# A change to a kernel

A Trainium2 kernel in Tile. Each change is traced through the code before it is run; then its result is given, and at the end why.

## The inputs

From the reference program:

~~~python
D_MODEL = 2048
BATCH = 1
SEQ = 128
DEPTH = 1
DEC_BATCH = 1
DEC_SEQ = 128
PAST_LEN = 128
GRID_W = 64
HEAD_DIM = 128
A_HEADS = 8
A_KV_HEADS = 2
A_GROUP = A_HEADS // A_KV_HEADS
A_WINDOW = 128
BLOCK = 128
B_HEADS = 8
NA_ROWS_MAX = 8
NA_COLS = 16
D_FF = 4 * D_MODEL
ROPE_THETA = 10000.0
EPS = 1e-6
NEG = -1e30
Q_BLOCK = 128
A_Q = A_HEADS * HEAD_DIM
A_KV = A_KV_HEADS * HEAD_DIM
B_QKV = B_HEADS * HEAD_DIM
SPLIT_POINTS = (A_Q, A_Q + A_KV, A_Q + 2 * A_KV, A_Q + 2 * A_KV + B_QKV,
                A_Q + 2 * A_KV + 2 * B_QKV, A_Q + 2 * A_KV + 3 * B_QKV,
                A_Q + 2 * A_KV + 3 * B_QKV + D_MODEL)
IN_WIDTH = A_Q + 2 * A_KV + 3 * B_QKV + 2 * D_MODEL
SCALE = HEAD_DIM ** -0.5
kernel_name = "hybrid_dit_window_gqa_natten_prefix_step"
_drawn_inputs = setup_inputs
def setup_inputs(seed: int = 0) -> dict:
    key = jax.random.key(seed)
    ks = jax.random.split(key, 24)
    f32 = jnp.float32
    def nrm(k, shape, scale):
        return jax.random.normal(k, shape, f32) * scale
    return {
        "x_prompt": nrm(ks[0], (BATCH, SEQ, D_MODEL), 1.0),
        "x_sample": nrm(ks[1], (DEC_BATCH, DEC_SEQ, D_MODEL), 1.0),
        "cache_a_k": nrm(ks[2], (DEC_BATCH, DEPTH, PAST_LEN, A_KV_HEADS, HEAD_DIM), 1.0),
        "cache_a_v": nrm(ks[3], (DEC_BATCH, DEPTH, PAST_LEN, A_KV_HEADS, HEAD_DIM), 1.0),
        "cache_b_k": nrm(ks[4], (DEC_BATCH, DEPTH, PAST_LEN, B_HEADS, HEAD_DIM), 1.0),
        "cache_b_v": nrm(ks[5], (DEC_BATCH, DEPTH, PAST_LEN, B_HEADS, HEAD_DIM), 1.0),
        "c": nrm(ks[6], (DEC_BATCH, D_MODEL), 1.0),
        "c_ctx": nrm(ks[7], (D_MODEL,), 1.0),
        "norm1_w": 1.0 + nrm(ks[8], (DEPTH, D_MODEL), 0.01),
        "norm2_w": 1.0 + nrm(ks[9], (DEPTH, D_MODEL), 0.01),
        "w_ada": nrm(ks[10], (DEPTH, D_MODEL, 6 * D_MODEL), D_MODEL ** -0.5),
        "b_ada": nrm(ks[11], (DEPTH, 6 * D_MODEL), 0.01),
        "w_in": nrm(ks[12], (DEPTH, D_MODEL, IN_WIDTH), D_MODEL ** -0.5),
        "q_norm_a": 1.0 + nrm(ks[13], (DEPTH, HEAD_DIM), 0.01),
        "k_norm_a": 1.0 + nrm(ks[14], (DEPTH, HEAD_DIM), 0.01),
        "q_norm_b": 1.0 + nrm(ks[15], (DEPTH, HEAD_DIM), 0.01),
        "k_norm_b": 1.0 + nrm(ks[16], (DEPTH, HEAD_DIM), 0.01),
        "sink_a": nrm(ks[17], (DEPTH, A_HEADS), 0.5),
        "rpb_b": nrm(ks[18], (DEPTH, B_HEADS, 2 * NA_ROWS_MAX - 1, 2 * NA_COLS - 1), 0.1),
        "w_br_a": nrm(ks[19], (DEPTH, A_Q, D_MODEL), A_Q ** -0.5),
        "w_br_b": nrm(ks[20], (DEPTH, B_QKV, D_MODEL), B_QKV ** -0.5),
        "w_out": nrm(ks[21], (DEPTH, D_MODEL, D_MODEL), D_MODEL ** -0.5),
        "w_up": nrm(ks[22], (DEPTH, D_MODEL, D_FF), D_MODEL ** -0.5),
        "w_down": nrm(ks[23], (DEPTH, D_FF, D_MODEL), D_FF ** -0.5),
    }
def setup_inputs(seed=0):
    import zlib
    import numpy as np
    out = dict(_drawn_inputs(seed))
    spreads = {}
    factors = {'cache_a_k': 2.736,
     'norm1_w': 6.395,
     'norm2_w': 32.191,
     'b_ada': 3.235,
     'q_norm_a': 8.0,
     'k_norm_a': 5.731,
     'q_norm_b': 8.0,
     'k_norm_b': 5.521,
     'sink_a': 8.0,
     'rpb_b': 8.0,
     'cache_a_v': 8.0,
     'cache_b_k': 8.0,
     'cache_b_v': 8.0}
    for name, (base, spread) in spreads.items():
        noise = np.random.default_rng([zlib.crc32(name.encode()), seed]).standard_normal(out[name].shape)
        drawn = base * np.exp(spread * noise) if base else spread * noise
        out[name] = __import__('jax').numpy.asarray(drawn.astype(out[name].dtype))
    for name, factor in factors.items():
        out[name] = (out[name] * factor).astype(out[name].dtype)
    return out
~~~

## The kernel

This version passes the check below. Parts that the changes do not touch are left out, as marked.

~~~python
from contextlib import ExitStack
import numpy as np
import concourse.bass as bass
import concourse.tile as tile
from concourse import mybir
from concourse._compat import with_exitstack
from concourse.masks import make_identity
F32 = mybir.dt.float32
F32R = mybir.dt.float32r
BF16 = mybir.dt.bfloat16
AF = mybir.ActivationFunctionType
OP = mybir.AluOpType
AX = mybir.AxisListType
P = 128
D = 2048
KC = D // P
HD = 128
NH = 8
GRID_W = 64
NA_COLS = 16
DFF = 8192
EPS = 1e-6
NEG = -1e30
SCALE = HD ** -0.5
GEN = 48
JOB_GAP = 5
JOB_AT = (0, 1, 3, 6, 8)
POST_AT = {("kvA", 0): -3, ("qA", 0): 0, ("qA", 1): 3, ("kB", 0): 6, ("qB", 0): 9, ("kB", 1): 13, ("qB", 1): 17}
LA = 4
T_AT = (4, 4)
PREP_IN = (4, 6)
LA_OUT = {3: 3, 4: 2, 5: 2, 6: 2, 7: 2, 8: 2}
RL = 4
SS_AT = (56,60,64,68,136,140,146,150)
FB_DVE = 8
DOT_RATE = ((44, 0.5), (52, 1.15), (72, 0.6), (88, 1.4), (112, 1.0), (120, 1.45), (152, 0.95), (168, 1.1))
DOT_G2 = 8, 3.2
PIECES = [[2 * i, 2 * i + 1] for i in range(8)]
CHUNKS = [2, 2, 2, 4, 6]
ADA_AT = [None, 3, 11, 18, 23, 29, 34, 39]
XS_AT = {1: 6, 2: 15, 3: 26}
COL = {"qA": 0, "kvA": 1024, "qB": 1536, "kB": 2560, "vB": 3584, "gA": 4608, "gB": 6656}
@with_exitstack
def tile_hybrid_step(ctx: ExitStack, tc: tile.TileContext, a):
    nc = tc.nc
    ctx.enter_context(tc.manual_schedule())
    cp = ctx.enter_context(tc.tile_pool(name="consts", bufs=1))
    gp = ctx.enter_context(tc.tile_pool(name="gen", bufs=GEN))
    sp = ctx.enter_context(tc.tile_pool(name="small", bufs=6))
    pacc = ctx.enter_context(tc.tile_pool(name="pacc", bufs=4, space=bass.MemoryType.PSUM))
    paux = ctx.enter_context(tc.tile_pool(name="paux", bufs=4, space=bass.MemoryType.PSUM))
    act, dve, pe, pool, sync = nc.scalar, nc.vector, nc.tensor, nc.gpsimd, nc.sync
    def G(name, dt=F32):
        return gp.tile([P, 1024], dt, name=name, tag="g")
    def SM(n, name):
        return sp.tile([P, 32], F32, name=name, tag="s", bufs=14)[:, :n]
    def bank(name, pool_=None):
        return (pool_ or paux).tile([P, 512], F32, name=name, tag="b")
    def copy(out, in_):
        act.activation(out, in_, AF.Copy)
    def split(hi, lo, full):
        copy(hi, full)
        dve.tensor_tensor(lo, full, hi.bitcast(F32), op=OP.subtract)
    cols = cp.tile([P, 164], F32, name="cols")
    act.dma_start(cols, a["cols"])
    xnT = [G(f"xnT{g}").rearrange("p (k s t) -> p k s t", k=4, s=2) for g in range(4)]
    for g in range(4):
# ... lines 68 to 72 left out
    dve.memset(wm, 0.0)
    ps_warm = bank("ps_warm", pacc)
    def warm(n):
        for _ in range(n):
            pe.matmul(ps_warm, wm[:, 0:P], wm, start=True, stop=True)
    onef = cp.tile([P, P], F32, name="onef")
    dve.memset(onef, 1.0)
    pw = cp.tile([P, 64], F32, name="pw")
    pool.memset(pw, -0.5)
    cpad = cp.tile([P, KC, 32], F32, name="cpad")
    pool.memset(cpad, 0.0)
    ident = cp.tile([P, P], F32, name="ident")
    make_identity(nc, ident)
    inv = cp.tile([P, 1], F32, name="inv")
    pool.memset(inv, 1.0 / (32 * D))
    first = SM(1, "first")
    act.activation(first, pw[:, 0:1], AF.Sigmoid)
    def rsqrt(out, in_, add):
        n = in_.shape[-1]
        t = SM(n, "rs")
        pool.tensor_scalar(t, in_, add, None, op0=OP.add)
        pool.tensor_tensor(out, t, pw[:, :n], op=OP.pow)
    warm(9)
    ps_ss = bank("ps_ss")
    def square_x(g):
        sq = G("sq")
        full = xnT[g].rearrange("p k s t -> p (k s t)")
        act.activation(sq[:, 0:512], full[:, 0:512], AF.Square)
        dve.tensor_tensor(sq[:, 512:1024], full[:, 512:1024], full[:, 512:1024], op=OP.mult)
        for k in range(4):
            pe.matmul(ps_ss[32 * k:32 * k + 32, 0:256], onef[:, 0:32], sq[:, 256 * k:256 * k + 256],
                      start=g == 0, stop=g == 3, tile_position=(0, 32 * k))
    square_x(0)
    sg = SM(32, "sg")
    act.activation(sg, cols[:, 0:32], AF.Sigmoid)
    dve.tensor_tensor(cpad[:, :, 0:2].rearrange("p k s -> p s k"),
                      cols[:, 0:32].rearrange("p (s k) -> p s k", s=2),
# ... lines 110 to 114 left out
    rt = cp.tile([P, 512], F32, name="rt")
    rD, rB = rt[:, 0:256].rearrange("p (s t) -> p s t", s=2), rt[:, 256:512]
    def stat_tok():
        ss = sp.tile([P, 512], F32, name="ss", tag="S", bufs=2)[:, 0:256]
        copy(ss, ps_ss[:, 0:256])
        for s in range(2):
            pe.matmul(ps_ss[:, 256 + s:257 + s], ss[:, s * P:s * P + P], inv, start=True, stop=True)
        dve.tensor_scalar(r, ps_ss[:, 256:258], EPS, None, op0=OP.add)
        pool.tensor_tensor(r, r, pw[:, 0:2], op=OP.pow)
        for s in range(2):
            dve.tensor_scalar(rD[:, s, :], ident, r[:, s:s + 1], None, op0=OP.mult)
    def stat_all():
        ps_r = bank("ps_r")[:, 0:256]
        pe.matmul(ps_r, onef, rD.rearrange("p s t -> p (s t)"), start=True, stop=True)
        copy(rB, ps_r)
    def x_scale(g, k0=0, k1=4):
        v = xnT[g][:, k0:k1].rearrange("p k s t -> p k (s t)")
        dve.tensor_tensor(v, v, rB.unsqueeze(1).to_broadcast([P, k1 - k0, 256]), op=OP.mult)
    def wsrc(w, k0, c0):
        return w[k0 // 2, c0 // 512]
    wsteps = []
    cal = {}
    def at(i, fn):
        cal.setdefault(i, []).append(fn)
    pre = {}
    loads = []
    def load_at(i, fn):
        loads.append((i, len(loads), fn))
    def add_step(src, mm, key, half=0):
        st = {"half": half, "mm": mm, "key": key, "i": len(wsteps)}
        wsteps.append(st)
        def load():
            st["raw"] = G("raw")
            sync.dma_start(st["raw"], src)
        load_at(st["i"] - LA, load)
    def add_w(w, k0, c0, mm, key):
        for half in range(2):
            add_step(wsrc(w, k0 + 2 * half, c0), mm, key, half)
    def prep_hi(st):
        st["hi"] = G("wH", F32R)
        copy(st["hi"], st["raw"])
    def prep_lo(st, k):
        if k == 0:
            st["lo"] = G("wL", F32R)
        c = slice(512 * k, 512 * k + 512)
        dve.tensor_tensor(st["lo"][:, c], st["raw"][:, c], st["hi"].bitcast(F32)[:, c], op=OP.subtract)
    def prep(st):
        if "hi" not in st:
            prep_hi(st)
        if "lo" not in st:
            st["lo"] = G("wL", F32R)
            dve.tensor_tensor(st["lo"], st["raw"], st["hi"].bitcast(F32), op=OP.subtract)
        st.pop("raw")
        st["hl"] = tuple(st.pop(n).rearrange("p (k n) -> p k n", k=2) for n in ("hi", "lo"))
    prep_next = [0]
    def prep_to(end):
        while prep_next[0] < min(len(wsteps), end):
            prep(wsteps[prep_next[0]])
            prep_next[0] += 1
    la_at = {}
    def run():
        loads.sort(key=lambda x: x[:2])
        for st in wsteps:
            while loads and loads[0][0] <= st["i"] + RL:
                loads.pop(0)[2]()
            for j in sorted(j for j in pre if j <= st["i"]):
                for fn in pre.pop(j):
                    fn()
            prep_to(st["i"] + la_at.get(st["i"], LA) + 1)
            st["mm"](st)
            st["hl"] = None
            for fn in cal.pop(st["i"], []):
                fn()
    def mm3(acc, stat, st, first, last, order=(0, 1)):
        wh, wl = st["hl"]
        for k in range(2):
            kk = 2 * st["half"] + k
            for tb in order:
                sh, sl = stat(kk, tb)
                f, l = first and k == 0, last and k == 1
                pe.matmul(acc[tb], sh, wh[:, k, :], start=f, stop=False)
                pe.matmul(acc[tb], sh, wl[:, k, :], start=False, stop=False)
                pe.matmul(acc[tb], sl, wh[:, k, :], start=False, stop=l)
    def pair_load(box, nsub, fb):
        for q in range(4):
            box[fb, q] = G("araw")
            sync.dma_start(box[fb, q], a["w_pair"][nsub, fb][:, 1024 * q:1024 * q + 1024])
    def pair_mm_q(box, j, fb, q):
        if j == 0 and q == 0:
            box["ps"] = bank("ps_ada")
        raw = box.pop((fb, q)).rearrange("p (k n) -> p k n", k=4)
        for k in range(4):
            pe.matmul(box["ps"][32 * k:32 * k + 32, 256 * j:256 * j + 256], cpad[:, 4 * q + k, :], raw[:, k, :],
                      start=j == 0 and q == 0, stop=j == 1 and q == 3, tile_position=(0, 32 * k))
    def pair_mm(box, j, fb):
        for q in range(4):
            pair_mm_q(box, j, fb, q)
    def ada_evac(box, n=512):
        box["S"] = sp.tile([P, 512], F32, name="S", tag="S", bufs=2)
        copy(box["S"][:, 0:n], box.pop("ps")[:, 0:n])
    mod = {}
    def ada_cols(box, nsub, k0, nk):
        shT, scT = mod[nsub]
        ps = bank("ps_sel")
        for i in range(2 * nk):
            pe.transpose(ps[:, i * P:(i + 1) * P], box["S"][:, i * P:(i + 1) * P], ident)
        ks = slice(k0, k0 + nk)
        t = SM(4 * nk, "t")
        dve.tensor_reduce(t.rearrange("p (i m) -> p i m", m=2),
                          ps[:, 0:2 * nk * P].rearrange("p (i j m) -> p i m j", j=4, m=32)[:, :, 0:2, :],
                          axis=AX.X, op=OP.add)
        tv = t.rearrange("p (k w s) -> p w k s", w=2, s=2)
        for w, dst in ((1, scT), (0, shT)):
            b = baT[:, 3 * nsub + w, ks].unsqueeze(2).to_broadcast([P, nk, 2])
            dve.tensor_tensor(dst[:, ks, :], tv[:, w], b, op=OP.add)
        dve.scalar_tensor_tensor(scT[:, ks, :], scT[:, ks, :], 1.0,
                                 nwT[:, nsub, ks].unsqueeze(2).to_broadcast([P, nk, 2]), op0=OP.add, op1=OP.mult)
    for n in range(2):
        mod[n] = (cp.tile([P, KC, 2], F32, name=f"shT{n}"), cp.tile([P, KC, 2], F32, name=f"scT{n}"))
    hH, hL = [None] * 4, [None] * 4
    def make_h(k0, nk):
        shT, scT = mod[0]
        g = k0 // 4
        if k0 % 4 == 0:
            hH[g], hL[g] = (G(f"h{x}{g}", F32R).rearrange("p (k s t) -> p k s t", k=4, s=2) for x in "HL")
        for kk in range(k0, k0 + nk):
            for s in range(2):
                v = xnT[g][:, kk % 4, s, :]
                if s:
                    dve.tensor_scalar(v, v, scT[:, kk, s:s + 1], shT[:, kk, s:s + 1], op0=OP.mult, op1=OP.add)
                else:
                    act.activation(v, v, AF.Identity, scale=scT[:, kk, s:s + 1], bias=shT[:, kk, s:s + 1])
    def split_h(k0, nk):
        g, ks = k0 // 4, slice(k0 % 4, k0 % 4 + nk)
        split(hH[g][:, ks], hL[g][:, ks], xnT[g][:, ks])
    def h_stat(g):
        return lambda kk, tb: (hH[g][:, kk, tb, :], hL[g][:, kk, tb, :])
    w_in = a["w_in"]
    first_units = [("qA", 0), ("qA", 1), ("kvA", 0), ("qB", 0), ("qB", 1), ("kB", 0), ("kB", 1), ("vB", 0), ("vB", 1)]
    late_units = []
    nf = len(first_units)
    units = {}
    def start_steps(u, k0, nk):
        box = {}
        def mm(st, kt):
            if kt == 0:
                box["acc"] = [bank("acc", pacc) for _ in range(2)]
            acc = box["acc"]
            wh, wl = st["hl"]
            last = kt + 2 == nk
            for k in range(2):
                g, kg = divmod(k0 + kt + k, 4)
                for tb in range(2):
                    sh, sl = hH[g][:, kg, tb, :], hL[g][:, kg, tb, :]
                    pe.matmul(acc[tb], sh, wh[:, k, :], start=kt == 0 and k == 0, stop=False)
                    pe.matmul(acc[tb], sh, wl[:, k, :], start=False, stop=False)
                    pe.matmul(acc[tb], sl, wh[:, k, :], start=False, stop=last and k == 1)
            if not last:
                return
            if k0 == 0:
                units[u] = G(f"u_{u[0]}{u[1]}").rearrange("p (s n) -> p s n", s=2)
            for tb in range(2):
                if k0 == 0:
                    copy(units[u][:, tb, :], acc[tb])
                else:
                    dve.tensor_tensor(units[u][:, tb, :], units[u][:, tb, :], acc[tb], op=OP.add)
            box.clear()
        for kt in range(0, nk, 2):
            add_step(wsrc(w_in, k0 + kt, COL[u[0]] + 512 * u[1]), lambda st, kt=kt: mm(st, kt), u)
    def pre_at(i, fn):
        pre.setdefault(i, []).append(fn)
    def mod_pair(f):
        box, k0 = {}, 2 * f
# ... lines 288 to 310 left out
        at(i, lambda g=g: x_scale(g))
    k0 = 0
    for nk in CHUNKS:
        for u in first_units:
            start_steps(u, k0, nk)
        k0 += nk
    def unit(w, c0, ktiles, stat, evac, key, order="both"):
        box = {}
        n = len(ktiles)
        for j, k0 in enumerate(ktiles):
            def mm(st, j=j):
                if j == 0 and st["half"] == 0:
                    box["acc"] = [bank("acc", pacc) for _ in range(2)]
                mm3(box["acc"], stat(j), st, j == 0 and st["half"] == 0, j == n - 1 and st["half"] == 1)
                if j == n - 1 and st["half"] == 1:
                    evac(box["acc"])
            add_w(w, k0, c0, mm, key)
    def unit_raw(u):
        def evac(acc):
            units[u] = G(f"u_{u[0]}{u[1]}").rearrange("p (s n) -> p s n", s=2)
            for tb in range(2):
                copy(units[u][:, tb, :], acc[tb])
        return evac
# ... lines 334 to 337 left out
    def unit_gate(u):
        def evac(acc):
            gates[u] = G(f"g_{u[0]}{u[1]}").rearrange("p (s n) -> p s n", s=2)
            for tb in range(2):
                act.activation(gates[u][:, tb, :], acc[tb], AF.Sigmoid if u in direct else AF.Copy)
        return evac
    direct = {("gA", 2), ("gA", 3)}
    for u in [("gB", n) for n in range(4)] + [("gA", n) for n in range(4)]:
        unit(w_in, COL[u[0]] + 512 * u[1], [0, 4, 8, 12], h_stat, unit_gate(u), u)
    def end_of(key):
        return max(st["i"] for st in wsteps if st["key"] == key)
    K2 = {}
    def load_consts():
        rc = G("rope")[:, 0:256].rearrange("p (a b c) -> p a b c", a=2, b=4)
        sync.dma_start(rc.rearrange("p a b c -> p (a b c)"), a["rope"])
        wb = cp.tile([P, 3, HD], F32, name="wb")
# ... lines 354 to 365 left out
        sk = cp.tile([P, 2, NH], F32, name="sink")
# ... lines 367 to 392 left out
    T = {}
    qk = {}
    def qk_stat(u, nh):
        raw = units[u]
        sq = G("sq").rearrange("p (s h d) -> p s h d", s=2, d=HD)[:, :, 0:nh, :]
        for s in range(2):
            act.activation(sq[:, s].rearrange("p h d -> p (h d)"), raw[:, s, 0:nh * HD], AF.Square)
        ssq, r = SM(2 * nh, "ssq"), SM(2 * nh, "rq")
        dve.tensor_reduce(ssq.rearrange("p (s h) -> p s h", s=2), sq, axis=AX.X, op=OP.add)
        rsqrt(r, ssq, HD * EPS)
        qk[u] = sq, r
    def qk_apply(u, nh):
        name, raw = u[0], units[u]
# ... lines 406 to 441 left out
    def v_out(u):
        pool.dma_start(a["new_b_v"][0, 0, :, 4 * u[1]:4 * u[1] + 4, :].rearrange("t h d -> t (h d)"), units[u][:, 0, :])
# ... lines 444 to 448 left out
        at(i, lambda u=u, nh=nh: qk_stat(u, nh))
# ... lines 450 to 455 left out
        st = {}
        nb = 1 + s
        nk = P * nb
        def kT(h, b):
            if mix == "A":
                return T["kvA", 0][:, s, g, :] if b == 0 else K2["kTcA"][:, g, :]
            return T["kB", g][:, s, h, :] if b == 0 else K2["kTcB"][:, 4 * g + h, :]
        def v(h, b):
            if mix == "A":
                return units["kvA", 0][:, s, 256 + g * P:256 + (g + 1) * P] if b == 0 else K2["ca"][:, 1, g, :]
            return units["vB", g][:, s, h * P:(h + 1) * P] if b == 0 else K2["cbv"][:, 4 * g + h, :]
        def scores():
            q = T["q" + mix, g]
            st["S"] = []
            for i in range(nb):
                st["S"].append(bank("ps_S"))
            hb = 4 // nb
            for h in range(4):
                for b in range(nb):
                    o = ((h % hb) * nb + b) * P
                    pe.matmul(st["S"][h // hb][:, o:o + P], q[:, s, h, :], kT(h, b), start=True, stop=True)
# ... lines 477 to 506 left out
        def normalise():
            den, prob = st["den"], st["P"]
            if mix == "A":
                dve.tensor_tensor(den, den, st["es"], op=OP.add)
            rd = SM(4, "rd")
            dve.reciprocal(rd, den)
            dve.tensor_tensor(prob[:, :, 0:nk], prob[:, :, 0:nk], rd.unsqueeze(2).to_broadcast([P, 4, nk]), op=OP.mult)
        def probs_T():
            st["PT"] = G("probT").rearrange("p (b h q) -> p b h q", b=2, h=4)
            for b in range(nb):
                ps = bank("ps_PT")
                for h in range(4):
                    pe.transpose(ps[:, h * P:(h + 1) * P], st["P"][:, h, b * P:(b + 1) * P], ident)
                copy(st["PT"][:, b].rearrange("p h q -> p (h q)"), ps)
# ... lines 521 to 543 left out
    def sigmoids():
        for u in gates:
            if u not in direct:
                t = gates[u].rearrange("p s n -> p (s n)")
                act.activation(t, t, AF.Sigmoid)
# ... lines 549 to 552 left out
    mt = {}
    def tT(src, hi, lo):
        for s in range(2):
            ps = bank("ps_T")
            for k in range(4):
                pe.transpose(ps[:, k * P:(k + 1) * P], src[:, s, k * P:(k + 1) * P], ident)
            psv = ps.rearrange("p (k t) -> p k t", k=4)
            copy(hi[:, :, s, :], psv)
            dve.tensor_tensor(lo[:, :, s, :], psv, hi[:, :, s, :].bitcast(F32), op=OP.subtract)
    def HL(name):
        return [G(name + x, F32R).rearrange("p (k s t) -> p k s t", k=4, s=2) for x in "HL"]
    def br_unit(n):
        def evac_a(acc):
            for s in range(2):
                dve.tensor_tensor(gates["gA", n][:, s, :], gates["gA", n][:, s, :], acc[s], op=OP.mult)
        def evac_b(acc):
            gb = gates.pop(("gB", n))
            ga = gates.pop(("gA", n))
            for s in range(2):
                dve.tensor_tensor(gb[:, s, :], gb[:, s, :], acc[s], op=OP.mult)
                dve.tensor_tensor(ga[:, s, :], ga[:, s, :], gb[:, s, :], op=OP.add)
            mt[n] = ga
        def stat(mix):
            return lambda j: (lambda kk, tb: (oH[mix, j][:, kk, tb, :], oL[mix, j][:, kk, tb, :]))
        unit(a["w_br_a"], 512 * n, [0, 4], stat("A"), evac_a, ("ya", n))
        unit(a["w_br_b"], 512 * n, [0, 4], stat("B"), evac_b, ("yb", n))
        def trans():
            mH[n], mL[n] = HL(f"m{n}")
            tT(mt.pop(n), mH[n], mL[n])
# ... lines 582 to 588 left out
    def load_x(n):
        x1[n] = G(f"x1_{n}").rearrange("p (s n) -> p s n", s=2)
        for s in range(2):
            sync.dma_start(x1[n][:, s, :], xin[s][:, n * 512:(n + 1) * 512])
    ssq2 = cp.tile([P, 2, 4], F32, name="ssq2")
    def resid(which, acc, n, s):
        t = sp.tile([P, 512], F32, name="t", tag="S", bufs=2)
        dve.tensor_tensor(t, gbc[which, n][:, s, :], acc, op=OP.mult)
        dve.tensor_tensor(x1[n][:, s, :], x1[n][:, s, :], t, op=OP.add)
    def square_sum(n, s):
        t = sp.tile([P, 512], F32, name="t", tag="S", bufs=2)
        act.activation(t, x1[n][:, s, :], AF.Square, accum_out=ssq2[:, s, n:n + 1])
    def m_stat(j):
        return lambda kk, tb: (mH[j][:, kk, tb, :], mL[j][:, kk, tb, :])
# ... lines 603 to 605 left out
    def out_unit(n):
        def evac(acc):
            for s in range(2):
                resid("g1", acc[s], n, s)
                square_sum(n, s)
        unit(a["w_out"], 512 * n, [0, 4, 8, 12], m_stat, evac, ("out", n))
    def split_unit(w, c0, stat, evac_s, key, mid):
        box = {"hl": []}
        tiles = [{} for _ in range(4)]
        def pass_s(s, at_k):
            for j in range(8):
                st = box["hl"][j]
                for k in range(2):
                    kk = 2 * (j % 2) + k
                    sh, sl = stat(j // 2)(kk, s)
                    pe.matmul(box["acc"][s], sh, st[0][:, k, :], start=j == 0 and k == 0, stop=False)
                    pe.matmul(box["acc"][s], sh, st[1][:, k, :], start=False, stop=False)
                    pe.matmul(box["acc"][s], sl, st[0][:, k, :], start=False, stop=j == 7 and k == 1)
                for fn in at_k.get(j, []):
                    fn()
            evac_s(box["acc"][s], s)
        for j in range(4):
            def mm(st, j=j):
                jj = 2 * j + st["half"]
                if jj == 0:
                    box["acc"] = [bank("acc", pacc) for _ in range(2)]
                box["hl"].append(st["hl"])
                stt = st["hl"]
                for k in range(2):
                    kk = 2 * st["half"] + k
                    sh, sl = stat(j)(kk, 0)
                    pe.matmul(box["acc"][0], sh, stt[0][:, k, :], start=jj == 0 and k == 0, stop=False)
                    pe.matmul(box["acc"][0], sh, stt[1][:, k, :], start=False, stop=False)
                    pe.matmul(box["acc"][0], sl, stt[0][:, k, :], start=False, stop=jj == 7 and k == 1)
                for fn in mid.get((0, jj), []):
                    fn()
                if jj == 7:
                    evac_s(box["acc"][0], 0)
                    pass_s(1, {i: mid.get((1, i), []) for i in range(8)})
                    box.clear()
            add_w(w, 4 * j, c0, mm, key)
    for n in range(3):
        out_unit(n)
    h2f, h2H, h2L = {}, {}, {}
    def norm2(s):
        sst, ms, r = SM(1, "ss"), SM(1, "ms"), SM(1, "r")
        dve.tensor_reduce(sst, ssq2[:, s, :], axis=AX.X, op=OP.add)
        dve.tensor_scalar(ms, sst, 1.0 / D, None, op0=OP.mult)
        rsqrt(r, ms, EPS)
        prep_to(end_of(("out", 3)) + 1 + PREP_IN[s])
        for n in range(4):
            if n not in h2f:
                h2f[n] = G(f"h2f{n}").rearrange("p (s n) -> p s n", s=2)
            if n % 2:
                act.activation(h2f[n][:, s, :], x1[n][:, s, :], AF.Copy, scale=r)
            else:
                dve.tensor_scalar(h2f[n][:, s, :], x1[n][:, s, :], r, None, op0=OP.mult)
    def norm2_T(s, g):
        shT, scT = mod[1]
        if g not in h2H:
            h2H[g], h2L[g] = HL(f"h2{g}")
        ps = bank("ps_h2")
        for k in range(4):
            pe.transpose(ps[:, k * P:(k + 1) * P], h2f[g][:, s, k * P:(k + 1) * P], ident)
        full = h2f[g][:, s, :].rearrange("p (k t) -> p k t", k=4)
        for k in range(4):
            kk = 4 * g + k
            if g % 2:
                dve.tensor_scalar(full[:, k, :], ps[:, k * P:(k + 1) * P], scT[:, kk, s:s + 1], shT[:, kk, s:s + 1],
                                  op0=OP.mult, op1=OP.add)
            else:
                act.activation(full[:, k, :], ps[:, k * P:(k + 1) * P], AF.Identity,
                               scale=scT[:, kk, s:s + 1], bias=shT[:, kk, s:s + 1])
    def norm2_split(s, g):
        split(h2H[g][:, :, s, :], h2L[g][:, :, s, :], h2f[g][:, s, :].rearrange("p (k t) -> p k t", k=4))
    def norm2_at(p, s):
        T, S = (lambda g: lambda: norm2_T(s, g)), (lambda g: lambda: norm2_split(s, g))
        j = T_AT[s]
        return {(p, j): [T(0), T(1), S(0)], (p, j + 1): [T(2), T(3), S(1)], (p, j + 2): [S(2), S(3)]}
    def evac_out3(acc, s):
        resid("g1", acc, 3, s)
        square_sum(3, s)
        norm2(s)
    split_unit(a["w_out"], 512 * 3, m_stat, evac_out3, ("out", 3), norm2_at(1, 0))
    aH, aL = {}, {}
    up_r = {}
    def h2_stat(j):
        return lambda kk, tb: (h2H[j][:, kk, tb, :], h2L[j][:, kk, tb, :])
    def up_evac(n, acc, s):
        if n not in up_r:
            up_r[n] = G(f"up{n}").rearrange("p (s n) -> p s n", s=2)
        act.activation(up_r[n][:, s, :], acc, AF.Relu)
        act.activation(up_r[n][:, s, :], up_r[n][:, s, :], AF.Square)
    def up_T(n):
        aH[n], aL[n] = HL(f"a{n}")
        tT(up_r.pop(n), aH[n], aL[n])
    def up_unit(n):
        w, c0 = a["w_up"], 512 * n
        if n == 0:
            split_unit(w, c0, h2_stat, lambda acc, s: up_evac(0, acc, s), ("up", 0), norm2_at(0, 1))
        else:
            unit(w, c0, [0, 4, 8, 12], h2_stat,
                 lambda acc: [up_evac(n, acc[s], s) for s in range(2)], ("up", n))
        at(end_of(("up", n)) + 2, lambda: up_T(n))
    def last_unit(w, c0, ktiles, stat, evac_s, key):
        box = {"hl": {}}
        n = 2 * len(ktiles)
        def mms(q, tb):
            wh, wl = box["hl"][q]
            for k in range(2):
                sh, sl = stat(q // 2)(2 * (q % 2) + k, tb)
                pe.matmul(box["acc"][tb], sh, wh[:, k, :], start=q == 0 and k == 0, stop=False)
                pe.matmul(box["acc"][tb], sh, wl[:, k, :], start=False, stop=False)
                pe.matmul(box["acc"][tb], sl, wh[:, k, :], start=False, stop=q == n - 1 and k == 1)
        for j, k0 in enumerate(ktiles):
            def mm(st, j=j):
                q = 2 * j + st["half"]
                if q == 0:
                    box["acc"] = [bank("acc", pacc) for _ in range(2)]
                box["hl"][q] = st["hl"]
                mms(q, 0)
                if q < n - 2:
                    mms(q, 1)
                if q == n - 1:
                    evac_s(box["acc"], 0)
                    mms(q - 1, 1)
                    mms(q, 1)
                    evac_s(box["acc"], 1)
                    box.clear()
            add_w(w, k0, c0, mm, key)
    dsum = {}
    last = len(PIECES) - 1
    def gate_sum(n):
        d = dsum.pop(n)
        for s in range(2):
            dve.tensor_tensor(d[:, s, :], d[:, s, :], gbc["g2", n][:, s, :], op=OP.mult)
            dve.tensor_tensor(x1[n][:, s, :], x1[n][:, s, :], d[:, s, :], op=OP.add)
    def out_s(acc, n, s):
        resid("g2", acc[s], n, s)
        out = a["y_prompt"] if s == 0 else a["y_sample"]
        sync.dma_start(out[0][:, n * 512:(n + 1) * 512], x1[n][:, s, :])
    def down_unit(p, n):
        def evac(acc):
            if p == 0:
                dsum[n] = G(f"dsum{n}").rearrange("p (s n) -> p s n", s=2)
            for s in range(2):
                if p == last:
                    out_s(acc, n, s)
                elif p == 0:
                    copy(dsum[n][:, s, :], acc[s])
                else:
                    dve.tensor_tensor(dsum[n][:, s, :], dsum[n][:, s, :], acc[s], op=OP.add)
        def stat(j):
            return lambda kk, tb: (aH[PIECES[p][j]][:, kk, tb, :], aL[PIECES[p][j]][:, kk, tb, :])
        if p == last and n == 3:
            last_unit(a["w_down"], 512 * n, [4 * j for j in PIECES[p]], stat, lambda acc, s: out_s(acc, n, s), ("down", p, n))
            return
        unit(a["w_down"], 512 * n, [4 * j for j in PIECES[p]], stat, evac, ("down", p, n))
        if p == last - 1:
            at(end_of(("down", p, n)) + 3, lambda: gate_sum(n))
    for n in PIECES[0]:
        up_unit(n)
    for p in range(len(PIECES)):
        nxt = PIECES[p + 1] if p + 1 < len(PIECES) else []
        for n in nxt[:1]:
            up_unit(n)
        for n in range(4):
            down_unit(p, n)
        for n in nxt[1:]:
            up_unit(n)
    def ex(i, fn):
        extra.setdefault(i, []).append(fn)
    extra = {}
    dp = ctx.enter_context(tc.tile_pool(name="dram", bufs=1, space=bass.MemoryType.DRAM))
    gcol = {n: cp.tile([P, 2, KC], F32, name=f"gc_{n}") for n in ("g1", "g2")}
    cB = {}
    def load_cond(h, tag):
        for s in range(2):
            cB[s, h, tag] = G(f"cB{s}")
            sync.dma_start(cB[s, h, tag], a["crow"][s:s + 1, 1024 * h:1024 * h + 1024].partition_broadcast(P))
    def silu_cond(s, h, tag):
        t, c = G("sgB"), cB[s, h, tag]
        act.activation(t, c, AF.Sigmoid)
        dve.tensor_tensor(c, c, t, op=OP.mult)
    def dot_load(box, job, h):
        which, fb = job
        box["raw"] = G("aT")
        src = a["w_gT"][which == "g2", fb, h] if which in gcol else a["w_adaT"][which, fb - FB_DVE, h]
        sync.dma_start(box["raw"], src)
    def dot(box, job, h, s, tag):
        which, fb = job
        if which in gcol:
            dst, part = gcol[which][:, s, fb:fb + 1], 2 + 3 * (which == "g2")
        else:
            dst, part = mod[1][which][:, fb, s:s + 1], 3 + which
        out = box["raw"] if s else sp.tile([P, 1024], BF16, name="junk", tag="S", bufs=2)
        dve.tensor_tensor_reduce(out, box["raw"], cB[s, h, tag], 1.0, dst if h else baT[:, part, fb:fb + 1],
                                 OP.mult, OP.add, dst)
    def dot_end():
        scT = mod[1][1][:, FB_DVE:KC, :]
        nw = nwT[:, 1, FB_DVE:KC].unsqueeze(2).to_broadcast([P, KC - FB_DVE, 2])
        dve.scalar_tensor_tensor(scT, scT, 1.0, nw, op0=OP.add, op1=OP.mult)
    grow = {}
    def gate_rows(which):
        ps = bank("ps_gr")
        pe.transpose(ps[0:2 * KC, 0:P], gcol[which].rearrange("p s k -> p (s k)"), ident)
        row = sp.tile([P, 512], F32, name="grow", tag="S", bufs=2)[0:2 * KC, 0:P]
        copy(row, ps[0:2 * KC, 0:P])
        grow[which] = dp.tile([2 * KC, P], F32, name=f"gr_{which}")
        sync.dma_start(grow[which], row)
    def gate_bc(which, n):
        gbc[which, n] = G(f"{which}_{n}").rearrange("p (s n) -> p s n", s=2)
        rows = grow[which].rearrange("(s k) f -> s (k f)", s=2)
        for s in range(2):
            sync.dma_start(gbc[which, n][:, s, :], rows[s:s + 1, 512 * n:512 * n + 512].partition_broadcast(P))
    def place(jobs, i0, rate, end):
        out, credit, i = [], 0.0, i0
        for job in jobs:
            while credit < 2.45:
                credit += [r for j, r in rate if j <= i][-1]
                i += 1
            credit -= 2.45
            out.append((i, job))
        assert i < end, (i, end)
        return out
    def dots(jobs, tag):
        for h in range(2):
            i0 = min(i for i, (job, hh) in jobs if hh == h)
            load_at(i0 - 5, lambda h=h: load_cond(h, tag))
            for s in range(2):
                ex(i0 - 3 + s, lambda s=s, h=h: silu_cond(s, h, tag))
        for i, (job, h) in jobs:
            box = {}
            load_at(i - 2, lambda box=box, job=job, h=h: dot_load(box, job, h))
            for s in range(2):
                ex(i + s, lambda box=box, job=job, h=h, s=s: dot(box, job, h, s, tag))
    g1 = [("g1", fb) for fb in range(KC)]
    ss = [(w, fb) for fb in range(FB_DVE, KC) for w in range(2)]
    placed = place([(j, 0) for j in g1 + ss] + [(j, 1) for j in g1 + ss], DOT_RATE[0][0], DOT_RATE, end_of(("out", 2)))
    dots(placed, "a")
    ex(placed[-1][0] + 2, dot_end)
    i = 2 + max(i for i, (job, h) in placed if job[0] == "g1")
    assert i + 6 < end_of(("out", 0)), i
    ex(i, lambda: gate_rows("g1"))
    for n in range(4):
        load_at(max(i + 6, end_of(("out", n)) - 6), lambda n=n: gate_bc("g1", n))
    for c in range(FB_DVE // 2):
        box = {}
        for j in range(2):
            i = SS_AT[2 * c + j]
            load_at(i, lambda box=box, c=c, j=j: pair_load(box, 1, 2 * c + j))
            ex(i, lambda box=box, c=c, j=j: pair_mm(box, j, 2 * c + j))
        ex(i, lambda box=box: ada_evac(box))
        ex(i + 1, lambda box=box, c=c: ada_cols(box, 1, 2 * c, 2))
    assert i + 1 <= end_of(("out", 2)), (i, end_of(("out", 2)))
    i0 = end_of(("up", 2)) + DOT_G2[0]
    g2 = [(i0 + int(DOT_G2[1] * n), (("g2", n % KC), n // KC)) for n in range(2 * KC)]
    dots(g2, "b")
    i = g2[-1][0] + 2
    ex(i, lambda: gate_rows("g2"))
    for n in range(4):
        e = end_of(("down", last - 1, n))
        assert i + 6 < e
        load_at(e - 6, lambda n=n: gate_bc("g2", n))
    e = end_of(("out", 3))
    for i in range(88, 120):
        la_at[i] = 3
    for i, v in LA_OUT.items():
        la_at[e + i] = v
    for i, fns in extra.items():
        cal[i] = fns + cal.get(i, [])
    run()
    assert not cal and not pre, (sorted(cal), sorted(pre))
_INS = ["x_prompt", "x_sample", "cache_a_k", "cache_a_v", "cache_b_k", "cache_b_v", "c", "c_ctx", "norm1_w", "norm2_w",
        "w_ada", "b_ada", "w_in", "q_norm_a", "k_norm_a", "q_norm_b", "k_norm_b", "sink_a", "rpb_b", "w_br_a", "w_br_b",
        "w_out", "w_up", "w_down"]
_OUTS = [("y_prompt", (1, 128, 2048)), ("y_sample", (1, 128, 2048)), ("new_a_k", (1, 1, 128, 2, 128)),
         ("new_a_v", (1, 1, 128, 2, 128)), ("new_b_k", (1, 1, 128, 8, 128)), ("new_b_v", (1, 1, 128, 8, 128))]
def _rope_table():
    n = HD // 4
    pos = np.arange(128)
    inv = np.float32(10000.0) ** (-np.arange(n, dtype=np.float32) / np.float32(n))
    out = np.zeros((128, 2, 4, n), np.float32)
    for i, p in enumerate((pos // GRID_W, pos % GRID_W)):
        ang = p.astype(np.float32)[:, None] * inv
        out[:, 0, 2 * i] = out[:, 0, 2 * i + 1] = np.cos(ang)
        out[:, 1, 2 * i], out[:, 1, 2 * i + 1] = -np.sin(ang), np.sin(ang)
    return out.reshape(128, 2 * HD)
def _layout(x):
    def tiles(w, n=512):
        k, m = w.shape
        return w.reshape(k // 256, 2, P, m // n, n).transpose(0, 3, 2, 1, 4).reshape(k // 256, m // n, P, 2 * n)
    out = {n: x[n] for n in ("x_prompt", "x_sample", "b_ada", "q_norm_a", "k_norm_a", "q_norm_b", "k_norm_b", "sink_a",
                             "cache_a_v", "cache_b_v")}
    for n in ("w_in", "w_br_a", "w_br_b", "w_out", "w_up", "w_down"):
        out[n] = tiles(x[n][0])
    out["xT"] = np.stack([x["x_prompt"][0], x["x_sample"][0]]).reshape(2, P, 4, 4, P).transpose(2, 4, 3, 0, 1).reshape(4, P, 1024)
    rows = np.concatenate([x["c_ctx"], x["c"][0], x["b_ada"][0], x["norm1_w"][0], x["norm2_w"][0]]
                          + [x[n][0] for n in ("q_norm_a", "k_norm_a", "q_norm_b", "k_norm_b")])
    out["cols"] = rows.reshape(164, P).T
    ada = x["w_ada"][0]
    pairs = []
    for p in (0, 3):
        w = ada[:, p * D:(p + 2) * D].reshape(KC, P, 2, KC, P)
        pairs.append(w.transpose(3, 1, 0, 2, 4).reshape(KC, P, KC * 2 * P))
    out["w_pair"] = np.stack(pairs)
    def rows_of(part, f0):
        w = ada[:, part * D + f0 * P:(part + 1) * D]
        return w.reshape(2, 1024, KC - f0, P).transpose(2, 0, 3, 1)
    out["w_adaT"] = np.stack([rows_of(p, FB_DVE) for p in (3, 4)])
    out["w_gT"] = np.stack([rows_of(p, 0) for p in (2, 5)])
    out["crow"] = np.stack([x["c_ctx"], x["c"][0]])
    out["cache_a_kT"] = x["cache_a_k"][0, 0].transpose(2, 1, 0)
    out["cache_b_kT"] = x["cache_b_k"][0, 0].transpose(2, 1, 0)
    q, k = np.arange(P)[:, None], np.arange(P)[None, :]
    rpb = x["rpb_b"][0]
    dr = k // GRID_W - q // GRID_W + rpb.shape[1] // 2
    dc = np.clip(k % GRID_W - q % GRID_W + rpb.shape[2] // 2, 0, rpb.shape[2] - 1)
    out["rpb_qk"] = rpb[:, dr, dc].transpose(1, 0, 2).reshape(P, NH * P)
    return {n: np.ascontiguousarray(v) for n, v in out.items()}
def kernel(**inputs):
    import concourse.bacc as bacc
    from concourse.bass_utils import run_bass_kernel_spmd
    nc = bacc.Bacc("TRN2", target_bir_lowering=False, num_devices=1)
    arrays, aps = {}, {}
    given = _layout({n: np.asarray(inputs[n]) for n in _INS})
    given["rope"] = _rope_table()
    for n, v in given.items():
        arrays[f"in_{n}"] = v
        aps[n] = nc.dram_tensor(f"in_{n}", v.shape, mybir.dt.from_np(v.dtype), kind="ExternalInput").ap()
    for n, shape in _OUTS:
        aps[n] = nc.dram_tensor(f"out_{n}", shape, F32, kind="ExternalOutput").ap()
    with tile.TileContext(nc) as tc:
        tile_hybrid_step(tc, aps)
    r = run_bass_kernel_spmd(nc, [arrays], core_ids=[0])
    return tuple(r.results[0][f"out_{n}"] for n, _ in _OUTS)
~~~

## The check

Each version is built for the chip and then run in the instruction-level simulator with its race detector on. The run must end, and the outputs must be finite and agree with the reference within bounds. A version can fail by a data race, a semaphore race, a deadlock, NaN or inf, wrong values, a read of memory that it has not written, or a refusal by the build. The simulator fills memory that was never written with NaN and refuses most reads of bytes that still belong to an earlier tile. Tile gives a tile its slot at its first write; tiles of one tag take their slots in the order in which the code first writes them, while other ready work may be reordered; a deadlock over slots is found when the kernel is built.

## Change 1, to the kernel above

~~~diff
--- before.py
+++ after.py
@@ -36,6 +36,9 @@
 DOT_RATE = ((44, 0.5), (52, 1.15), (72, 0.6), (88, 1.4), (112, 1.0), (120, 1.45), (152, 0.95), (168, 1.1))
 DOT_G2 = 8, 3.2
 PIECES = [[2 * i, 2 * i + 1] for i in range(8)]
+FAST = {p: (0, 7) for p in range(1, 8)}
+NFAST, T_PAIR = 2, (10, 12)
+LA_MLP = 2
 CHUNKS = [2, 2, 2, 4, 6]
 ADA_AT = [None, 3, 11, 18, 23, 29, 34, 39]
 XS_AT = {1: 6, 2: 15, 3: 26}
@@ -159,6 +162,9 @@
         c = slice(512 * k, 512 * k + 512)
         dve.tensor_tensor(st["lo"][:, c], st["raw"][:, c], st["hi"].bitcast(F32)[:, c], op=OP.subtract)
     def prep(st):
+        if "prep" in st:
+            st.pop("prep")()
+            return
         if "hi" not in st:
             prep_hi(st)
         if "lo" not in st:
@@ -183,6 +189,7 @@
             prep_to(st["i"] + la_at.get(st["i"], LA) + 1)
             st["mm"](st)
             st["hl"] = None
+            st["mm"] = None
             for fn in cal.pop(st["i"], []):
                 fn()
     def mm3(acc, stat, st, first, last, order=(0, 1)):
@@ -733,6 +740,117 @@
                     evac_s(box["acc"], 1)
                     box.clear()
             add_w(w, k0, c0, mm, key)
+    sH, sL = {}, {}
+    def fast_stat(g):
+        h = h2f[g].rearrange("p s (q k t) -> p s q k t", q=2, k=2)
+        a11, a12, a21, a22 = (h[:, s, :, k, :] for s in range(2) for k in range(2))
+        full = G("sfull")
+        t = full.rearrange("p (c q t) -> p c q t", c=4, q=2)
+        sH[g], sL[g] = (G(f"s{x}{g}", F32R) for x in "HL")
+        dve.tensor_tensor(t[:, 0], a21, a22, op=OP.subtract)
+        dve.tensor_tensor(t[:, 1], t[:, 0], a11, op=OP.subtract)
+        dve.tensor_tensor(t[:, 2], a11, a21, op=OP.subtract)
+        dve.tensor_tensor(t[:, 3], a12, t[:, 1], op=OP.add)
+        split(sH[g], sL[g], full)
+        sH[g], sL[g] = (x.rearrange("p (c q t) -> p c q t", c=4, q=2) for x in (sH[g], sL[g]))
+    def up_pair(p):
+        n0, n1 = PIECES[p]
+        w, box, key = a["w_up"], {}, ("up", n0)
+        fast = FAST[p]
+        def mm(name, stat, hi, lo, l, finish=()):
+            acc, f = box[name], name not in box["begun"]
+            box["begun"].add(name)
+            pe.matmul(acc, stat[0], hi, start=f, stop=False)
+            pe.matmul(acc, stat[0], lo, start=False, stop=False)
+            pe.matmul(acc, stat[1], hi, start=False, stop=l)
+        def x(j, k, s):
+            g, kk = j // 2, 2 * (j % 2) + k
+            return h2H[g][:, kk, s, :], h2L[g][:, kk, s, :]
+        def sc(j, c):
+            return sH[j // 2][:, c, j % 2, :], sL[j // 2][:, c, j % 2, :]
+        def open_banks():
+            box["begun"] = set()
+            for name in ("Q1", "Q2", "Q6", "Q7"):
+                box[name] = bank(name, pacc)
+            for name in ("Q3", "Q4", "Q5") + (("Z",) if len(fast) < 8 else ()):
+                box[name] = bank(name)
+        order = sorted(range(8), key=lambda i: i)
+        kinds = [i in fast for i in order]
+        assert kinds[0] and kinds[-1]
+        jf = iter(range(NFAST))
+        js = iter(range(NFAST, 8))
+        nf = 0
+        for pos, is_fast in enumerate(kinds):
+            end = pos == 7
+            if not is_fast:
+                j = next(js)
+                for i, (n, names) in enumerate(((n0, ("Q2", "Q4")), (n1, ("Q3", "Z")))):
+                    lastz = not any(not k for k in kinds[pos + 1:])
+                    def plain(st, j=j, names=names, lastz=lastz):
+                        wh, wl = st["hl"]
+                        for k in range(2):
+                            for s in range(2):
+                                mm(names[s], x(j, k, s), wh[:, k, :], wl[:, k, :], names[s] == "Z" and lastz and k == 1)
+                    add_step(wsrc(w, 2 * j, 512 * n), plain, key)
+                continue
+            j = next(jf)
+            b = {}
+            def prep_x(b=b):
+                b["XH"] = G("XH", F32R)
+                copy(b["XH"], b["x"]["raw"])
+            def prep_y(b=b):
+                X, Y = b["x"].pop("raw"), b["y"].pop("raw")
+                b["YB"], b["XL"] = G("YB", F32R), G("XL", F32R)
+                b["tH"], b["tL"], b["uH"], b["uL"] = (G(n, F32R) for n in ("tH", "tL", "uH", "uL"))
+                t = G("t13")
+                copy(b["YB"][:, 0:512], Y[:, 512:1024])
+                dve.tensor_tensor(t.rearrange("p (a n) -> p a n", a=2), X.rearrange("p (a n) -> p a n", a=2),
+                                  Y[:, 0:512].unsqueeze(1).to_broadcast([P, 2, 512]), op=OP.add)
+                copy(b["tH"], t)
+                dve.tensor_tensor(Y[:, 0:512], t[:, 0:512], X[:, 512:1024], op=OP.add)
+                dve.tensor_tensor(b["YB"][:, 512:1024], Y[:, 512:1024], b["YB"][:, 0:512].bitcast(F32), op=OP.subtract)
+                dve.tensor_tensor(Y[:, 512:1024], Y[:, 0:512], Y[:, 512:1024], op=OP.add)
+                copy(b["uH"], Y)
+                dve.tensor_tensor(b["XL"], X, b["XH"].bitcast(F32), op=OP.subtract)
+                dve.tensor_tensor(b["tL"], t, b["tH"].bitcast(F32), op=OP.subtract)
+                dve.tensor_tensor(b["uL"], Y, b["uH"].bitcast(F32), op=OP.subtract)
+            def mm_x(st, b=b, j=j, pos=pos, end=end):
+                if pos == 0:
+                    open_banks()
+                mm("Q1", x(j, 0, 0), b["XH"][:, 0:512], b["XL"][:, 0:512], end)
+                if not end:
+                    mm("Q3", sc(j, 3), b["XH"][:, 512:1024], b["XL"][:, 512:1024], False)
+            def mm_y(st, b=b, j=j, end=end):
+                u0, u1 = (G(f"up{n}").rearrange("p (s n) -> p s n", s=2) for n in (n0, n1)) if end else (None, None)
+                if end:
+                    copy(u0[:, 0, :], box["Q1"])
+                lo, hi = slice(0, 512), slice(512, 1024)
+                todo = [("Q6", sc(j, 1), b["uH"][:, lo], b["uL"][:, lo]), ("Q2", x(j, 1, 0), b["YB"][:, lo], b["YB"][:, hi]),
+                        ("Q7", sc(j, 2), b["tH"][:, hi], b["tL"][:, hi]), ("Q4", x(j, 1, 1), b["uH"][:, hi], b["uL"][:, hi]),
+                        ("Q5", sc(j, 0), b["tH"][:, lo], b["tL"][:, lo])]
+                if end:
+                    todo.append(("Q3", sc(j, 3), b["XH"][:, hi], b["XL"][:, hi]))
+                add, sub = OP.add, OP.subtract
+                post = {"Q6": [(u1[:, 0, :], u0[:, 0, :], "Q6", add)], "Q2": [(u0[:, 0, :], u0[:, 0, :], "Q2", add)],
+                        "Q7": [(u1[:, 1, :], u1[:, 0, :], "Q7", add)], "Q4": [(u0[:, 1, :], u1[:, 1, :], "Q4", add)],
+                        "Q5": [(u1[:, 0, :], "Q5", u1[:, 0, :], sub), (u1[:, 1, :], "Q5", u1[:, 1, :], sub)]
+                        + ([(u1[:, 1, :], u1[:, 1, :], "Z", add)] if "Z" in box else []),
+                        "Q3": [(u1[:, 0, :], u1[:, 0, :], "Q3", add)]} if end else {}
+                for name, stat, h, l in todo:
+                    mm(name, stat, h, l, end)
+                    for out, i0, i1, op in post.get(name, []):
+                        dve.tensor_tensor(out, *(box[v] if isinstance(v, str) else v for v in (i0, i1)), op=op)
+                b.clear()
+                if end:
+                    for n, u in ((n0, u0), (n1, u1)):
+                        up_r[n] = u
+                        for f in (AF.Relu, AF.Square):
+                            act.activation(u.rearrange("p s n -> p (s n)"), u.rearrange("p s n -> p (s n)"), f)
+                    box.clear()
+            for i, (nm, pf, mf) in enumerate((("x", prep_x, mm_x), ("y", prep_y, mm_y))):
+                add_step(a["w_upF"][p - 1, j, i], mf, key)
+                b[nm] = wsteps[-1]
+                wsteps[-1]["prep"] = pf
     dsum = {}
     last = len(PIECES) - 1
     def gate_sum(n):
@@ -765,14 +883,15 @@
             at(end_of(("down", p, n)) + 3, lambda: gate_sum(n))
     for n in PIECES[0]:
         up_unit(n)
+    for g in range((NFAST + 1) // 2):
+        at(end_of(("up", 0)) + 1 + g, lambda g=g: fast_stat(g))
     for p in range(len(PIECES)):
-        nxt = PIECES[p + 1] if p + 1 < len(PIECES) else []
-        for n in nxt[:1]:
-            up_unit(n)
+        if p < last:
+            up_pair(p + 1)
+            for n, i in zip(PIECES[p + 1], T_PAIR):
+                at(len(wsteps) + i, lambda n=n: up_T(n))
         for n in range(4):
             down_unit(p, n)
-        for n in nxt[1:]:
-            up_unit(n)
     def ex(i, fn):
         extra.setdefault(i, []).append(fn)
     extra = {}
@@ -858,7 +977,7 @@
         ex(i, lambda box=box: ada_evac(box))
         ex(i + 1, lambda box=box, c=c: ada_cols(box, 1, 2 * c, 2))
     assert i + 1 <= end_of(("out", 2)), (i, end_of(("out", 2)))
-    i0 = end_of(("up", 2)) + DOT_G2[0]
+    i0 = end_of(("up", 1)) + DOT_G2[0]
     g2 = [(i0 + int(DOT_G2[1] * n), (("g2", n % KC), n // KC)) for n in range(2 * KC)]
     dots(g2, "b")
     i = g2[-1][0] + 2
@@ -870,6 +989,8 @@
     e = end_of(("out", 3))
     for i in range(88, 120):
         la_at[i] = 3
+    for i in range(end_of(("up", 1)), len(wsteps)):
+        la_at[i] = LA_MLP
     for i, v in LA_OUT.items():
         la_at[e + i] = v
     for i, fns in extra.items():
@@ -899,6 +1020,10 @@
                              "cache_a_v", "cache_b_v")}
     for n in ("w_in", "w_br_a", "w_br_b", "w_out", "w_up", "w_down"):
         out[n] = tiles(x[n][0])
+    wu = x["w_up"][0].reshape(8, 2, P, 8, 2, 512)
+    wu = wu[:NFAST, :, :, 1:]
+    f = [np.concatenate([wu[:, 0, :, :, 0], wu[:, 1, :, :, 1]], -1), np.concatenate([wu[:, 0, :, :, 1], wu[:, 1, :, :, 0]], -1)]
+    out["w_upF"] = np.stack(f, 0).transpose(3, 1, 0, 2, 4)
     out["xT"] = np.stack([x["x_prompt"][0], x["x_sample"][0]]).reshape(2, P, 4, 4, P).transpose(2, 4, 3, 0, 1).reshape(4, P, 1024)
     rows = np.concatenate([x["c_ctx"], x["c"][0], x["b_ada"][0], x["norm1_w"][0], x["norm2_w"][0]]
                           + [x[n][0] for n in ("q_norm_a", "k_norm_a", "q_norm_b", "k_norm_b")])
~~~

### Trace

1. Hunks in order.
 - Constants: `FAST` = (0, 7) for pairs 1 to 7, `NFAST` = 2, `T_PAIR` = (10, 12), `LA_MLP` = 2.
 - `prep`: a step may carry its own "prep" and return early. `run`: drops `st["mm"]`.
 - `fast_stat`: tag "g" tiles `sfull`, `sH`, `sL`, read from `h2f[0]`.
 - `up_pair`: eight PSUM banks (four `pacc`, four `paux`), "g" tiles XH, XL, YB, tH, tL, uH, uL, t13.
 - Main loop: `up_pair(p + 1)` before the down units; `up_T` placed 10 and 12 steps into them.
 - `i0` for the g2 dots counts from `end_of(("up", 1))`; `la_at` is 2 from there on; `_layout` adds `w_upF`.

2. Layout of `w_upF`. `wu` is (8, 2, P, 8, 2, 512), cut to (2, 2, P, 7, 2, 512). Each concatenation is (2, P, 7, 1024). The stack is (2, 2, P, 7, 1024), and the transpose gives (7, j, i, P, 1024). `a["w_upF"][p - 1, j, i]` is then [P, 1024], the shape of `raw`. X is b11 | b22 and Y is b12 | b21. This closes.

3. Is the algebra right? Let U = b11+b12+b22. `prep_y` makes t = (b11+b12 | b22+b12) and u = (U | U+b21). `fast_stat` makes a21-a22, a21-a22-a11, a11-a21 and a12+a21-a22-a11.
 - Q1+Q6+Q7 = a21·b11 - a22·U. Adding Q4 = a22(U+b21) gives c21.
 - Q5 minus that same sum gives a21·b12 + a22·b22 = c22.
 - Q5-(Q1+Q6)+Q3 gives a11·b12 + a12·b22 = c12, and Q1+Q2 gives c11.
 - The plain steps add into Q2, Q4, Q3 and Z, each of which reaches only one result.
 - `post` handles Q6 before Q2, so `u0[:, 0, :]` still holds Q1 when it is added to Q6.
 
 The values agree.

4. Does each operand exist before it is read? At step E+1, with E = `end_of(("up", 1))`, `prep_to` runs through E+3 exclusive, so `prep_x` and `prep_y` both precede `mm_x`. XL is therefore written first. `prep_y` pops both raws, and the early return in `prep` avoids a second pop. `fast_stat(0)` runs after step `end_of(("up", 0)) + 1`, when both passes of the split unit have issued the s=1 `norm2_T` for group 0. NFAST = 2 needs only j = 0 and 1, both in group 0. Plain steps take j = 2 to 7, which covers the rest of K.

5. Start and stop flags. `begun` gives one `start=True` per bank per pair. Each bank holds a single accumulation group, so the whole-bank clear the Trainium skill's PSUM page states for the first matmul touches no second group. Q1 stops in the last `mm_x`, Z at pos 6 (`lastz` true, k = 1), the others in the last `mm_y`. DVE post-operations read at most one PSUM operand each: `(u1, "Q5", u1)` has one. That limit on PSUM page inputs is met.

6. Step counts. A pair has pos 0 and 7 fast (2 steps each) and pos 1 to 6 plain (2 each): 16 steps. Four down units of 4 steps make 16 more. Pair p occupies E+1+32(p-1) through E+16+32(p-1).

7. Who else wants `paux` while a pair is open? Its `bufs=4`; Q3, Q4, Q5 and Z all take it, because `len(fast) < 8` is true. First writes for pair 1: Q3 at E+1, Q4 and Q5 at E+2, Z at E+4. `up_T(1)` falls after E+2, where `tT` takes two `ps_T` in turn. Three slots are held, so `ps_T` uses the fourth, its ACT and DVE readers free it, and Z follows. That closes. For pair tiles, `T_PAIR` puts `up_T` 10 and 12 steps after the pair's end, inside the 16 down steps and before the next `open_banks`.

8. `gate_rows("g2")` is the remaining `paux` user. The g2 list has 32 entries, `i0` = E+8, and the last is i0 + int(3.2·31) = i0 + 99 = E+107. `i = g2[-1][0] + 2` is E+109. Pair 4 occupies E+97 to E+112, so E+109 is the first step of pos 6.

9. State there. Q3 began at E+97, Q4 and Q5 at E+98, Z at E+100. All four `paux` slots are owned. Their only readers are the `post` lists in the closing `mm_y`, step E+112. `gate_rows` does `ps = bank("ps_gr")` and then `pe.transpose(ps[0:2 * KC, 0:P], ...)`, a first write needing a fifth `paux` slot.

10. Can a slot open before that transpose? Q4, Q5 and Q3 receive their last matmuls in the `mm_y` of E+112, and Z its last in E+110, with its read in the `post` entry after Q5. All these matmuls follow the transpose in code on the tensor queue. The kernel enters `tc.manual_schedule()`, so PE instructions are taken to keep code order; the Trainium skill's tensor page says matmuls start and complete in program order, with only weight loads pulled ahead. The transpose waits for Q3, Q4, Q5 or Z to be released, the release waits for DVE, and DVE waits for matmuls queued behind the transpose. This is a cycle. Moving later matmuls ahead of the transpose would break it, which is the residual doubt.

11. Is there a bank that might spare it? `pacc` is separate, and `bank("ps_gr")` names no pool, so it uses `paux`. Without Z one `paux` slot would be free; here Z exists. The assertion `i + 6 < e` compares only with the down units of piece 6 and does not catch the overlap.

12. Tag "g" near the last down step before a pair: x1 4, h2 8, s 2, dsum 4, a 8, raws 6, prepared 9, cB and aT about 4: about 45 of 48, plus temporary t13. Tight, but no certain cycle emerges.

13. Ranking. Algebra, layout and operand lifetimes close. The `paux` exhaustion at step E+109 is met on code order and leaves `ps_gr` without a slot. The forecast is a deadlock over PSUM slots, found at build.

Verdict before the run: it deadlocks (chance of passing: 13 in 100).

### Result

The version deadlocked.

~~~text
DeadlockException: Deadlock detected!
Tile ps_gr_8837 (needed by I-8838, InstMatmult from kernel.py::930) is waiting for a slot of tag 'b' of pool 'paux' (bufs=4); all of that tag's slots are held by Q3_8594, Q4_8595, Q5_8596, Z_8597.
If the tiles on a line above must be live at the same time, raise bufs= for their tag or give some of them another tag.
  line 1063, in kernel: with tile.TileContext(nc) as tc:
~~~

## Trying a fix

Steps 8 to 10 found it: `ps_gr_8837` is the transpose of `gate_rows("g2")`, and `Q3_8594`, `Q4_8595`, `Q5_8596` and `Z_8597` own all four `paux` slots until their pair closes. The repair must place that call after `end_of(("up", 8))`; `pacc` is equally full.

~~~diff
--- before.py
+++ after.py
@@ -981,5 +981,5 @@
     g2 = [(i0 + int(DOT_G2[1] * n), (("g2", n % KC), n // KC)) for n in range(2 * KC)]
     dots(g2, "b")
-    i = g2[-1][0] + 2
+    i = max(g2[-1][0] + 2, end_of(("up", PIECES[4][0])) + 2)
     ex(i, lambda: gate_rows("g2"))
     for n in range(4):
~~~

The call moves from E+109 to E+114, two steps past the close of pair 4 at E+112, so every matmul and read that frees the `paux` banks precedes the transpose. The next `ps_T` comes at E+123, and the gate loads come far later, in the down units of piece 6. The new risk is small; a hidden fault could still be the 48 slots of tag "g" around later pairs, where the dots have ended and pressure is lower. Chance of passing: 86 in 100.

The patched version passed the check.

The run confirms that the deadlock is gone and that tag "g" holds out; the patched version was not run on a chip. It cures the fault for the check and keeps the block product. The try's "must place that call after" is too strong: callbacks of E+112 follow `mm_y`. The forecast's "in the down units of piece 6" is false: the first gate load is keyed `e - 6` = E+206, inside pair 7.

## Why change 1 failed

Tiles of one tag share `bufs` slots, and a slot is free only when its holder's last use is done. The code gives the count of four and the message confirms it. Before the change nothing held `paux` across steps here: `up_unit` accumulates in `pacc`, and only short-lived `ps_T` tiles share `paux` in that stretch, so a freed slot was always near wherever `gate_rows("g2")` fell.

On a chip. The build stops while the instructions are being ordered, so no program exists and nothing reaches a chip.

The trace in hindsight. The forecast was right. Steps 8 to 10 decided it, and the patched version, which moves only that call, passed.

Some side claims are false. Step 4, "through E+3 exclusive": at step E+1 the call is `prep_to(E+1+2+1)`, so the exclusive end is E+4 and E+3 is prepared; its conclusion stands. Step 4 also has both passes of the split unit issue the s=1 `norm2_T` of group 0: `norm2_at(0, 1)` places it in the first pass alone, at j = 4, which is still before `fast_stat(0)`. Step 7, "10 and 12 steps after the pair's end": `len(wsteps) + i` counts from the next step, so 11 and 13 after the last one; both still lie inside the 16 down steps.

Step 10 took `manual_schedule()` to keep the tensor order, a guess about the builder; the deadlock agrees with it. The 45 of 48 in step 12 is an estimate; the pass shows that the slots suffice, not that the count is right.

To carry over. When a change holds every slot of a tag across steps, list each callback placed by step number that takes the same tag, and compute whether its step falls between the first write of the last held tile and the read that releases one. If it does, and that read waits for work that `manual_schedule()` keeps queued behind the callback's own first write, the build deadlocks.
